# A change to a kernel

A Trainium2 kernel in Tile for eight cores. Each change is traced through the code before it is run; then its result is given, and at the end why.

## The inputs

From the reference program:

~~~python
D_MODEL = 1024
BATCH = 1
SEQ = 1024
DEPTH = 1
ML_H = 4
ML_HD = D_MODEL // 8
ML_W = ML_H * ML_HD
ML_CONV = 4
ML_CHUNK = 64
ATT_H = 8
ATT_KV = 2
ATT_HD = 64
ATT_W = ATT_H * ATT_HD
WINDOW = 128
ATT_BLOCK = WINDOW
ROPE_THETA = 10000.0
MIX_W = ML_W + ATT_W
IN_COLS = 4 * ML_W + 2 * ML_H + ATT_W + 2 * ATT_KV * ATT_HD
D_FF = 2816
FFN_CONV = 3
N_MOD = 6
RMS_EPS = 1e-6
kernel_name = "hybrid_mlstm_swa_convffn_layer"
_drawn_inputs = setup_float32
def setup_float32(seed: int = 0) -> dict:
    key = jax.random.key(0)
    ks = jax.random.split(key, 24)
    f32 = jnp.float32
    nrm = lambda k, shp, s: jax.random.normal(k, shp, f32) * s
    gain = lambda k, shp: 1.0 + 0.05 * jax.random.normal(k, shp, f32)
    L = DEPTH
    f_bias = jnp.linspace(3.0, 6.0, ML_H, dtype=f32)[None, :] + nrm(ks[7], (L, ML_H), 0.1)
    return {
        "x": nrm(ks[0], (BATCH, SEQ, D_MODEL), 1.0),
        "c": nrm(ks[1], (BATCH, D_MODEL), 1.0),
        "w_ada": nrm(ks[2], (L, D_MODEL, N_MOD * D_MODEL), 0.5 * D_MODEL ** -0.5),
        "b_ada": nrm(ks[3], (L, N_MOD * D_MODEL), 0.02),
        "pre_mix_g": gain(ks[4], (L, D_MODEL)),
        "w_in": nrm(ks[5], (L, D_MODEL, IN_COLS), D_MODEL ** -0.5),
        "ml_conv_w": nrm(ks[6], (L, ML_CONV, 2 * ML_W), ML_CONV ** -0.5),
        "ml_conv_b": nrm(ks[8], (L, 2 * ML_W), 0.02),
        "ml_i_b": nrm(ks[9], (L, ML_H), 0.1),
        "ml_f_b": f_bias,
        "ml_norm_g": gain(ks[10], (L, ML_H, ML_HD)),
        "attn_sinks": nrm(ks[11], (L, ATT_H), 1.0),
        "attn_norm_g": gain(ks[12], (L, ATT_W)),
        "w_out": nrm(ks[13], (L, MIX_W, D_MODEL), MIX_W ** -0.5),
        "post_mix_g": gain(ks[14], (L, D_MODEL)),
        "pre_ffn_g": gain(ks[15], (L, D_MODEL)),
        "w_up": nrm(ks[16], (L, D_MODEL, 2 * D_FF), D_MODEL ** -0.5),
        "ffn_conv_w": nrm(ks[17], (L, FFN_CONV, 2 * D_FF), FFN_CONV ** -0.5),
        "ffn_conv_b": nrm(ks[18], (L, 2 * D_FF), 0.02),
        "w_down": nrm(ks[19], (L, D_FF, D_MODEL), D_FF ** -0.5),
        "post_ffn_g": gain(ks[20], (L, D_MODEL)),
    }
def setup_float32(seed=0):
    import zlib
    import numpy as np
    out = dict(_drawn_inputs(seed))
    spreads = {}
    factors = {'pre_mix_g': 3.941,
     'ml_conv_b': 64.0,
     'ml_i_b': 200.0,
     'ml_norm_g': 7.908,
     'attn_sinks': 22.9,
     'attn_norm_g': 4.366,
     'post_mix_g': 4.058,
     'pre_ffn_g': 2.942,
     'ffn_conv_b': 7.449,
     'post_ffn_g': 4.208}
    for name, (base, spread) in spreads.items():
        noise = np.random.default_rng([zlib.crc32(name.encode()), seed]).standard_normal(out[name].shape)
        drawn = base * np.exp(spread * noise) if base else spread * noise
        out[name] = __import__('jax').numpy.asarray(drawn.astype(out[name].dtype))
    for name, factor in factors.items():
        out[name] = (out[name] * factor).astype(out[name].dtype)
    return out
def setup_inputs():
    return {k: jnp.asarray(v).astype(jnp.bfloat16) for k, v in setup_float32(0).items()}
~~~

## The kernel

This version passes the check below. Parts that the changes do not touch are left out, as marked.

~~~python
import math
import numpy as np
import ml_dtypes
import concourse.bass as bass
from concourse import mybir
from concourse.replica_groups import get_dma_mask_from_physical, logical_to_physical_core_id
BF = mybir.dt.bfloat16
F32 = mybir.dt.float32
I32 = mybir.dt.int32
ET = mybir.EngineType
OP = mybir.AluOpType
AF = mybir.ActivationFunctionType
AX = mybir.AxisListType
NEG = -1e30
EPS = 1e-6
LN_S = math.log(0.25 / math.sqrt(128.0))
def input_shard_spec():
    return {
        "w_down": (None, "hbm", None),
        "w_ada": (None, ("core_a", "core_b", "hbm"), None),
        "c": (None, ("core_a", "core_b", "hbm")),
    }
def _consts():
# ... lines 24 to 39 left out
    for b in range(8):
        kt[b, :, 0:128] = eye
        kt[b, :, 148:276] = rope[128 * b:128 * b + 128]
        kt[b, :, 276:404] = rope[128 * b + 128:128 * b + 256]
        am = np.where(ok & (kj >= 128) if b == 0 else ok, 0.0, NEG).astype(ml_dtypes.bfloat16)
        kt[b, :, 404:532] = am.view(np.float32)
        pc = kt[b, :, 128:148]
        pc[:, 0] = 1.0 if b > 0 else 0.0
        pc[:, 1] = 1.0 if b % 2 == 0 else 0.0
        for j in range(8):
            pc[:, 2 + j] = 1.0 if j < b else 0.0
            pc[:, 10 + j] = 0.0 if j < b else NEG
    return kt.reshape(1024, 532), bfc.astype(ml_dtypes.bfloat16)
def _peer(arm, r):
    ph = logical_to_physical_core_id(arm.logical - arm.logical % 8 + r, 0)
    me = int(arm) % 128
    return dict(pid=ph % 8, routing_id=arm.pa.rid, dma_engine_mask=get_dma_mask_from_physical(me, ph))
def _from(arm, r):
    ph = logical_to_physical_core_id(arm.logical - arm.logical % 8 + r, 0)
    return bin(get_dma_mask_from_physical(ph, int(arm) % 128)).count("1")
def kernel(tc, ins, outs):
# ... lines 61 to 65 left out
    V, S, G, T = nc.vector, nc.scalar, nc.gpsimd, nc.tensor
    dep = mybir.DependencyInfo(mybir.DependencyClass.Sync, mybir.DependencyReason.DATA)
    def x2d(n):
        a = ins[n]
        return a.rearrange("o a b -> (o a) b")
    with tc.sbuf_pool(name="sb", bufs=1) as sb, tc.psum_pool(name="ps", bufs=1) as ps:
        def st(shape, dt, name, tag=None):
            return sb.tile(shape, dt, name=name, tag=tag or name)
        def pt(shape=(128, 512), dt=F32, tag="b", bufs=4, name="pb"):
            return ps.tile(list(shape), dt, name=name, tag=tag, bufs=bufs)
        def rsqrt(y, x, bias, scale=1.0):
            t = sb.tile([128, 4], F32, name="lt", tag="lt", bufs=2)[:, 0:x.shape[1]]
            S.activation(t, x, AF.Ln, bias=bias, scale=scale)
            S.activation(y, t, AF.Exp, scale=-0.5)
        mod1 = st([128, 8, 16], F32, "mod1")
        mod2 = st([128, 8, 32], F32, "mod2")
        stall = st([128, 7, 532], BF, "stall")
        halo1 = st([128, 8, 2], BF, "halo1")
        halo2 = st([128, 8, 2], BF, "halo2")
        hxp = st([128, 8, 130], BF, "hxp")
        yr = st([128, 1024], BF, "yr")
        gath = st([128, 4, 7, 256], BF, "gath")
# ... lines 88 to 100 left out
        lnS = st([128, 1], F32, "lnS")
        hxo = st([128, 8, 130], BF, "hxo")
        vaug = st([128, 4, 129], BF, "vaug")
        va = st([128, 2, 2, 65], BF, "va")
# ... lines 105 to 109 left out
        V.memset(zr[:], 0.0)
        V.memset(hxo[:, :, 0:2], 0.0)
        V.memset(vaug[:, :, 128:129], 1.0)
        V.memset(va[:, :, :, 64:65], 1.0)
        for i in range(4):
            V.memset(Sx[i][:], 0.0)
        def ld(t, src, eng=None):
            return (eng or nc.sync).dma_start(out=t, in_=src)
        with tc.manual_schedule(engines={ET.PE, ET.Activation, ET.DVE, ET.Pool, ET.SP}), \
             tc.collective(replica_groups=[list(range(8))],
                           shared_outs=[mod1[:], mod2[:], stall[:], hxp[:], halo1[:], halo2[:], yr[:], gath[:]],
                           sems=11) as cx:
            s_m1, s_m2, s_st, s_h, s_halo, s_y, s_loc, *s_o = cx.sems
            A_ = nc.scalar
# ... lines 124 to 159 left out
            def bulk(t, src):
                d = ld(t, src)
                if len(chain) >= 3:
                    tc.add_manual_dep(d.ins, chain[-3].ins.name, dep, reason="pace")
                chain.append(d)
            wi = {}
            def load_wi(nm, lo, n):
                t = st([128, 8, n], BF, "wi_" + nm)
                wi[nm] = t
                for i in range(n // 256):
                    bulk(t[:, :, i * 256:(i + 1) * 256], win[:, :, lo + i * 256:lo + (i + 1) * 256])
            def load_main():
                load_wi("v", 1024, 512)
                for d in chain:
                    tc.add_manual_dep(d.ins, m1mm.ins.name, dep, reason="pace")
                ld(kt[:, 0:148], d_kt[bass.ds(pid * 128, 128), 0:148])
                load_wi("k", 512, 512)
                ld(kt[:, 148:532], d_kt[bass.ds(pid * 128, 128), 148:532])
                load_wi("kv", 2568, 256)
                load_wi("a", 2056, 512)
                load_wi("q", 0, 512)
            def load_main2():
                load_wi("o", 1536, 512)
                n0 = len(chain)
                for i in range(2):
                    bulk(wa2[:, i * 2048:(i + 1) * 2048], wada[:, 2048 + i * 2048:4096 + i * 2048])
                for m in smc:
                    tc.add_manual_dep(chain[n0].ins, m.ins.name, dep, reason="pace")
                for i in (2, 3, 0, 1):
                    bulk(wo[:, 2 * i:2 * i + 2, :], wov[:, 2 * i:2 * i + 2, :])
# ... lines 190 to 192 left out
            wupv = x2d("w_up").rearrange("(k p) n -> p k n", p=128)
            wu = {}
            def load_wu(j, tag):
                n = 256 if j < 5 else 128
                t = st([128, 8, 2, n], BF, f"wu{j}", tag)
                wu[j] = t
                for gv in range(2):
                    bulk(t[:, :, gv, :], wupv[:, :, bass.ds(cc_ * 1408 + gv * 2816 + j * 256, n)])
            wd = {}
            wdv = x2d("w_down").rearrange("(k p) n -> p k n", p=128)
            def load_wd(j, tag):
                n = 4 if j < 2 else 3
                t = st([128, 4, 1024], BF, f"wd{j}", tag)
                wd[j] = t
                for i in range(0, n, 2):
                    m = min(n, i + 2)
                    bulk(t[:, i:m, :], wdv[:, 4 * j + i:4 * j + m, :])
            pw = pt(tag="y")
            def fill(t, n):
                for _ in range(n):
                    T.matmul(t, warm[:, 0:128], warm[:], start=True, stop=True)
            def warmup(n):
                fill(pw[:], n)
            warmup(5)
            ce = st([128, 1], F32, "ce")
            S.activation(ce[:], cvec[:], AF.Exp, scale=-1.0)
            V.tensor_scalar_add(ce[:], ce[:], 1.0)
            V.reciprocal(ce[:], ce[:])
# ... lines 221 to 224 left out
            for j in range(16):
                mm = T.matmul(pm[:, j:j + 1], wa1[:, j * 128:(j + 1) * 128], cact[:], start=True, stop=True)
                m1mm = mm
            m1p = st([128, 16], F32, "m1p")
# ... lines 229 to 244 left out
            S.activation(junk[:], xh[:], AF.Square, accum_out=ssx[:, 0:1])
            pca = pt(dt=BF, shape=(128, 1024), tag="y")
            T.transpose(pca[:, 0:56], crA[:], ident[0:56, 0:56])
            cA = st([128, 56], F32, "cA")
# ... lines 249 to 253 left out
            def build_dq(tiles, eng):
                for i in tiles:
                    for tap in range(4):
                        c_ = tap * 8 + i
                        if eng is G:
                            G.tensor_tensor(dq[:, c_, :], ident, ccol[:, c_:c_ + 1].to_broadcast([128, 128]), OP.mult)
                        else:
                            V.tensor_scalar_mul(dq[:, c_, :], ident, ccol[:, c_:c_ + 1])
            AB1 = st([128, 16], F32, "AB1")
            V.tensor_reduce(AB1[:], mod1[:].rearrange("p r f -> p f r"), AX.X, OP.add)
            V.tensor_tensor(AB1[:], AB1[:], cA[:, 8:24], OP.add)
            V.scalar_tensor_tensor(AB1[:, 8:16], AB1[:, 8:16], 1.0, cA[:, 0:8], OP.add, OP.mult)
            phs = []
            def x_t(xs_):
                for k4 in range(2):
                    ph = pt(dt=BF, shape=(128, 1024))
                    for kk in range(4):
                        k = 4 * k4 + kk
                        T.transpose(ph[:, kk * 128:(kk + 1) * 128], xs_[:, k * 128:(k + 1) * 128], ident)
                    phs.append(ph)
            x_t(xso)
            pcc = pt(dt=BF, shape=(128, 1024), tag="y")
            T.transpose(pcc[:, 0:48], crow[0:48, :], ident[0:48, 0:48])
            ccol = st([128, 48], F32, "ccol")
            V.tensor_copy(ccol[:], pcc[:, 0:48])
            warmup(2)
            hT = st([128, 8, 256], BF, "hT", "S4")
            def h_evac(own):
                for kk in range(4):
                    for k4 in range(2):
                        k = 4 * k4 + kk
                        dst = hT[:, k, own * 128:own * 128 + 128]
                        src = phs[(0 if own else 2) + k4][:, kk * 128:(kk + 1) * 128]
                        if k4 == 0:
                            V.tensor_scalar(dst, src, AB1[:, 8 + k:9 + k], AB1[:, k:k + 1], OP.mult, OP.add)
                        else:
                            S.activation(dst, src, AF.Identity, bias=AB1[:, k:k + 1], scale=AB1[:, 8 + k:9 + k])
            h_evac(1)
            build_dq((4, 5, 6, 7), G)
# ... lines 293 to 304 left out
            V.scalar_tensor_tensor(fn[:], fr[:], -1.0, fr[:], OP.mult, OP.max)
            S.activation(ge[:], fn[:], AF.Exp, scale=-1.0)
            S.activation(ge[:], ge[:], AF.Ln, bias=1.0)
            V.tensor_scalar_mul(hT[:, :, 125:128], hT[:, :, 125:128], pc[:, 0:1])
            V.scalar_tensor_tensor(fr[:], fr[:], 0.0, ge[:], OP.min, OP.subtract)
            V.tensor_tensor_scan(Fr[:], fr[:], zr[:], 0.0, OP.add, OP.add)
            V.tensor_scalar_add(ir[:], pgs[0][0:4, 0:128], bfc_[:, 0:1])
            V.tensor_tensor(ar[:], ir[:], Fr[:], OP.subtract)
# ... lines 313 to 317 left out
            def qk_proj(base, jps=(0, 1)):
                for jp in jps:
                    pu = pt(shape=(128, 2, 256))
                    for jj in range(2):
                        j = 2 * jp + jj
                        for k in range(8):
                            T.matmul(pu[:, jj, 0:131], wi["q" if base == 0 else "k"][:, k, j * 128:(j + 1) * 128], hT[:, k, 125:256], start=k == 0, stop=k == 7)
                    i = base + 2 * jp
                    (S.copy if jp == (base == 0) else V.tensor_copy)(wie[:, i:i + 2, 0:131], pu[:, :, 0:131])
            def qk_conv(base, mm_only=False):
                pq_ = pt(shape=(128, 4, 128))
                for j in range(4):
                    i = base + j
                    T.matmul(pq_[:, j, :], crow[:], ident[:, 32 + i:33 + i].to_broadcast([128, 128]), start=True, stop=False)
                    for tap in range(4):
                        T.matmul(pq_[:, j, :], dq[:, tap * 8 + i, :], wie[:, i, tap:tap + 128], start=False, stop=tap == 3)
                if mm_only:
                    return pq_
                qk_silu(base, pq_)
            thq = []
            def qk_silu(base, pq_, both=True):
                th = sb.tile([128, 4, 128], F32, name="th", tag="rp1", bufs=1)
                S.activation(th[:], pq_[:], AF.Tanh, scale=0.5)
                if both:
                    V.scalar_tensor_tensor(qkT[:, base:base + 4, :], th[:], 1.0, pq_[:], OP.add, OP.mult)
                else:
                    thq.append(th)
            def gate_cols():
                pT_ = pt(tag="y")
                id4 = identf[0:4, 0:4]
                T.matmul(pT_[:, 12:16], Mr[:, 127:128].to_broadcast([4, 128]), id4, start=True, stop=True)
                T.matmul(pT_[:, 16:20], Fr[:, 127:128].to_broadcast([4, 128]), id4, start=True, stop=True)
                T.transpose(pT_[:, 0:4], ar[:], id4)
                T.transpose(pT_[:, 4:8], Mr[:], id4)
                T.transpose(pT_[:, 8:12], Fr[:], id4)
                return pT_
# ... lines 354 to 358 left out
            S.copy(vaug[:, :, 0:128], pv[:].rearrange("p (h d) -> p h d", h=4))
            pq4 = qk_conv(4, True)
            pT_ = gate_cols()
            T.transpose(pT_[:, 256:512].bitcast(BF)[:, 0:24], crC[:], ident[0:24, 0:24])
            GC = st([128, 20], F32, "GC")
# ... lines 364 to 367 left out
            V.tensor_tensor(wsb[:], acol, AFt[:, 0:4], OP.subtract)
            S.activation(wsb[:], wsb[:], AF.Exp, bias=lnS[:])
            stm = st([128, 532], BF, "stm")
            V.tensor_copy(stm[:, 516:532].bitcast(F32), AFt)
# ... lines 372 to 376 left out
            V.tensor_copy(cC[:], pT_[:, 256:512].bitcast(BF)[:, 0:24])
            pkv = pt(shape=(128, 2, 256))
            def kv_proj(i):
                for k in range(8):
                    T.matmul(pkv[:, i, :], hT[:, k, i * 128:(i + 1) * 128], wi["kv"][:, k, :], start=k == 0, stop=k == 7)
# ... lines 382 to 384 left out
            ktok = st([128, 512], BF, "ktok")
            pk = pt(dt=BF, shape=(128, 1024), tag="y")
            for h in range(4):
                T.transpose(pk[:, h * 128:(h + 1) * 128], qkT[:, 4 + h, :], ident)
            V.tensor_copy(ktok[:], pk[:, 0:512])
            def q_proj():
                pq = pt()
                for k in range(8):
                    T.matmul(pq[:, 0:256], hT[:, k, 128:256], wi["a"][:, k, len(pqs) * 256:(len(pqs) + 1) * 256], start=k == 0, stop=k == 7)
                pqs.append(pq)
            pqs = []
            q_proj()
            smc = []
            for i in range(2):
                pC = pt(shape=(128, 2, 256), tag="y")
                for hh in range(2):
                    h = 2 * i + hh
                    T.matmul(pC[:, hh, 0:129], ktok[:, h * 128:(h + 1) * 128], wv[:, h, :], start=True, stop=True)
                smc.append(S.copy(stm[:, i * 258:(i + 1) * 258].rearrange("p (h d) -> p h d", h=2), pC[:, :, 0:129]))
            load_main2()
            frow = st([88, 128], BF, "frow")
            fcw = x2d("ffn_conv_w")
            def load_frow():
                for tap in range(3):
                    for gv in range(2):
                        i = (tap * 2 + gv) * 11
                        ld(frow[i:i + 11, :], fcw[tap:tap + 1, bass.ds(ccg * 1408 + gv * 2816, 1408)].rearrange("o (k p) -> (o k) p", p=128), G)
                for gv in range(2):
                    i = 66 + gv * 11
                    ld(frow[i:i + 11, :], ins["ffn_conv_b"][:, bass.ds(ccg * 1408 + gv * 2816, 1408)].rearrange("o (k p) -> (o k) p", p=128), G)
            build_dq((0, 1, 2, 3), G)
            ccg = nc.gpsimd.partition_id() & 1
# ... lines 417 to 428 left out
            t1 = sb.tile([128, 2, 2, 64], F32, name="rp1", tag="rp1", bufs=1)
            t2 = sb.tile([128, 2, 2, 64], F32, name="rp2", tag="rp2", bufs=1)
            ksrc = pkv[:, :, 0:128].rearrange("p t (h d) -> p t h d", h=2)
            rb = lambda lo, n: rope[:, :, lo:lo + n].unsqueeze(2).to_broadcast([128, 2, 2, n])
            V.tensor_tensor(t1[:], ksrc, rb(0, 64), OP.mult)
            V.tensor_tensor(t2[:, :, :, 0:32], ksrc[:, :, :, 32:64], rb(64, 32), OP.mult)
            V.tensor_tensor(t2[:, :, :, 32:64], ksrc[:, :, :, 0:32], rb(96, 32), OP.mult)
            V.tensor_tensor(kr[:], t1[:], t2[:], OP.add)
            for g in range(2):
                if g:
                    q_proj()
                pq = pqs[g]
                t1 = sb.tile([128, 4, 64], F32, name="rq1", tag=f"rq1{g}", bufs=1)
                t2 = sb.tile([128, 4, 64], F32, name="rq2", tag=f"rq2{g}", bufs=1)
                qsrc = pq[:, 0:256].rearrange("p (h d) -> p h d", h=4)
                rq = lambda lo, n: rope[:, 1:2, lo:lo + n].to_broadcast([128, 4, n])
                V.tensor_tensor(t1[:], qsrc, rq(0, 64), OP.mult)
                V.tensor_tensor(t2[:, :, 0:32], qsrc[:, :, 32:64], rq(64, 32), OP.mult)
                V.tensor_tensor(t2[:, :, 32:64], qsrc[:, :, 0:32], rq(96, 32), OP.mult)
                V.tensor_tensor(qr[:, :, g, :], t1[:], t2[:], OP.add)
            kaT = st([128, 256], BF, "kaT")
            qaT = st([128, 4, 128], BF, "qaT")
            ptk = pt(dt=BF, shape=(128, 1024), tag="y")
            for i in range(2):
                T.transpose(ptk[:, i * 128:(i + 1) * 128], kr[:, i, :, :].rearrange("p g d -> p (g d)"), ident)
            S.copy(kaT[:], ptk[:, 0:256])
            psc = {}
            def masks():
                for p in range(2):
                    for g in range(2):
                        pb = pt(shape=(128, 2, 256), tag="y")
                        psc[p, g] = pb
                        T.matmul(pb[:], ident, am[:].unsqueeze(1).to_broadcast([128, 2, 256]), start=True, stop=False)
            masks()
            qk_proj(0, (0,))
            ptq = pt(dt=BF, shape=(128, 1024), tag="b")
            for i in range(4):
                T.transpose(ptq[:, i * 128:(i + 1) * 128], qr[:, i, :, :].rearrange("p g d -> p (g d)"), ident)
# ... lines 467 to 472 left out
            for (p, g), pb in psc.items():
                for ii in range(2):
                    T.matmul(pb[:, ii, :], qaT[64 * g:64 * g + 64, 2 * p + ii, :], kaT[64 * g:64 * g + 64, :], start=False, stop=ii == 1)
            for p in range(2):
                c2 = slice(2 * p, 2 * p + 2)
# ... lines 478 to 480 left out
            for p in range(2):
                for g in range(2):
                    for ii in range(2):
                        i = 2 * p + ii
                        S.activation(pr[:, g, i, :], psc[p, g][:, ii, :], AF.Exp, bias=nm[:, g, i:i + 1], scale=0.125)
            pm2 = pt()
            pq_ = qk_conv(0, True)
            pTs = st([128, 4, 2, 2, 128], BF, "pTs", "wi_kv")
            load_wu(0, None)
# ... lines 490 to 496 left out
            for i, sh in enumerate((1, 2, 4)):
                V.tensor_tensor(Sx[i + 1][:, :, 0:8], Sx[i][:, :, 0:8], Sx[i][:, :, sh:sh + 8], OP.add)
            Ax = st([128, 4, 8], F32, "Ax")
            V.tensor_tensor(Ax[:, :, 0:7], sAF[:, :, 0:4].rearrange("p j h -> p h j"), Sx[3][:, :, 0:7], OP.add)
            V.tensor_tensor(Ax[:, :, 0:7], Ax[:, :, 0:7], pc[:, 10:17].unsqueeze(1).to_broadcast([128, 4, 7]), OP.add)
            V.tensor_copy(Ax[:, :, 7:8], Sx[3][:, :, 0:1])
            Mp = st([128, 4], F32, "Mp")
# ... lines 504 to 508 left out
            def carry_i(j, eng):
                q_ = sb.tile([128, 4, 128], BF, name="qs", tag="qs", bufs=7)
                eng.tensor_tensor(q_[:], ident.unsqueeze(1).to_broadcast([128, 4, 128]), Axb[:, :, j:j + 1].to_broadcast([128, 4, 128]), OP.mult)
                qs[j] = q_
            def p_t(i, en):
                pp = pt(dt=BF, shape=(128, 1024), tag="y")
                for g in range(2):
                    for kb in range(2):
                        T.transpose(pp[:, (g * 2 + kb) * 128:(g * 2 + kb + 1) * 128], pr[:, g, i, kb * 128:(kb + 1) * 128], ident)
                (S.copy if en is S else V.tensor_copy)(pTs[:, i, :, :, :].rearrange("p g k t -> p (g k t)"), pp[:, 0:512])
            for j in (0, 1):
                carry_i(j, G)
# ... lines 521 to 527 left out
            V.tensor_tensor(esk[:], nm[:], nsk[:], OP.subtract)
            qk_silu(0, pq_, False)
            po = pt()
            def o_mm(ks):
                for k in ks:
                    T.matmul(po[:], hT[:, k, 128:256], wi["o"][:, k, :], start=k == 0, stop=k == 7)
# ... lines 534 to 536 left out
            for j in range(32):
                T.matmul(pm2[:, j:j + 1], wa2[:, j * 128:(j + 1) * 128], cact[:], start=True, stop=True)
            m2p = st([128, 32], F32, "m2p")
            V.tensor_copy(m2p[:], pm2[:, 0:32])
# ... lines 541 to 543 left out
            cx.wait_inc(s_m2, minc, acquire=[mod2[:]])
            pE = pt(shape=(128, 4, 128))
            T.matmul(pE[0:4, 0, 0:1], Mp[:], identf[:, 0:1], start=True, stop=True)
            Mpr = st([4, 1], F32, "Mpr")
            V.tensor_copy(Mpr[:], pE[0:4, 0, 0:1])
# ... lines 549 to 552 left out
            E2r = st([4, 128], BF, "E2r")
            S.activation(E2r[:], Mtr[:], AF.Exp, bias=Mpr[:, 0:1], scale=-1.0)
            V.scalar_tensor_tensor(qkT[:, 0:4, :], thq[0][:], 1.0, pq_[:], OP.add, OP.mult)
            S.activation(esk[:], esk[:], AF.Exp)
            S.activation(em2[:], em2[:], AF.Exp, scale=2.0)
            o_mm(range(4, 8))
            poa = [pt(shape=(128, 4, 128), tag="y") for _ in range(2)]
            for g in range(2):
                for i in range(4):
                    for kb in range(2):
                        T.matmul(poa[g][:, i, 0:65], pTs[:, i, g, kb, :], va[:, kb, g, :], start=kb == 0, stop=kb == 1)
            DT = st([128, 4, 128], BF, "DT")
            pD = pt(shape=(128, 4, 128))
            sel = [ident[0:4, h:h + 1].to_broadcast([4, 128]) for h in range(4)]
            T.matmul(pD[:], ident, cmask.unsqueeze(1).to_broadcast([128, 4, 128]), start=True, stop=False)
            for h in range(4):
                T.matmul(pD[:, h, :], ah[:], sel[h], start=False, stop=False)
                T.matmul(pD[:, h, :], al[:], sel[h], start=False, stop=False)
            for h in range(4):
                T.matmul(pD[:, h, :], sel[h], nMh[:], start=False, stop=False)
                T.matmul(pD[:, h, :], sel[h], nMl[:], start=False, stop=h == 3)
            for h in range(4):
                T.matmul(pE[:, h, :], sel[h], E2r[:], start=True, stop=True)
            oat = st([128, 2, 4, 64], F32, "oat")
            rd = st([128, 2, 4], F32, "rd")
            for g in range(2):
                V.tensor_tensor(rd[:, g, :], poa[g][:, :, 64], esk[:, g, :], OP.add)
            V.reciprocal(rd[:], rd[:])
            for g in range(2):
# ... lines 582 to 587 left out
            sg = st([128, 4, 128], BF, "sg")
            S.activation(sg[:], po[:].rearrange("p (h d) -> p h d", h=4), AF.Tanh, scale=0.5)
            S.preload_act_table_set("natural_log_exp_and_others")
            S.activation(DT[:], pD[:], AF.Exp, bias=lnS[:])
            ssa = st([128, 1], F32, "ssa")
            S.activation(junk[:, 0:512], oat[:].rearrange("p g i d -> p (g i d)"), AF.Square, accum_out=ssa[:])
# ... lines 594 to 596 left out
            S.mul(hcat[:, 4:8, :].rearrange("p a b -> p (a b)"), oat[:].rearrange("p g i d -> p (g i d)"), ra[:])
            G.tensor_scalar(sg[:], sg[:], 1.0, 0.5, OP.add, OP.mult)
            pS = pt()
            for h in range(4):
                T.matmul(pS[:, h * 128:(h + 1) * 128], qkT[:, 4 + h, :], qkT[:, h, :], start=True, stop=True)
            sD = st([128, 4, 128], BF, "sD")
            cst = st([128, 4, 129], BF, "cst")
            pCs = [pt(shape=(128, 2, 256)) for _ in range(2)]
            fill(pCs[1][:].rearrange("p a b -> p (a b)"), 3)
            for h in range(4):
                for j in range(7):
                    T.matmul(pCs[h // 2][:, h % 2, 0:129], qs[j][:, h, :], stall[:, j, h * 129:(h + 1) * 129], start=j == 0, stop=j == 6)
            V.tensor_tensor(sD[:], pS[:].rearrange("p (h t) -> p h t", h=4), DT[:], OP.mult)
            pN = [pt(shape=(128, 2, 256)) for _ in range(2)]
            for h in range(4):
                T.matmul(pN[h // 2][:, h % 2, 0:129], sD[:, h, :], vaug[:, h, :], start=h % 2 == 0, stop=False)
            for i in range(2):
                (S.copy if i else V.tensor_copy)(cst[:, 2 * i:2 * i + 2, :], pCs[i][:, :, 0:129])
            hcT = st([128, 8, 128], BF, "hcT", "S2c")
            yb = [slice(0, 512), slice(512, 768), slice(768, 1024)]
            py = [pt(tag="y", shape=(128, b.stop - b.start)) for b in yb]
            qs_ = [slice(256 * q, 256 * q + 256) for q in range(4)]
            pths = []
            for jp in range(2):
                pth = pt(dt=BF, shape=(128, 1024))
                for j in range(2):
                    T.transpose(pth[:, j * 128:(j + 1) * 128], hcat[:, 4 + jp * 2 + j, :], ident)
                    pths.append(pth[:, j * 128:(j + 1) * 128])
            for h in range(4):
                T.matmul(pN[h // 2][:, h % 2, 0:129], qE[:, h, :], cst[:, h, :], start=False, stop=h % 2 == 1)
            AB2 = st([128, 32], F32, "AB2")
            V.tensor_reduce(AB2[:], mod2[:].rearrange("p r f -> p f r"), AX.X, OP.add)
            G.tensor_tensor(AB2[:], AB2[:], cA[:, 24:56], OP.add)
            G.tensor_tensor(AB2[:, 0:8], AB2[:, 0:8], cC[:, 0:8], OP.mult)
            G.tensor_tensor(AB2[:, 24:32], AB2[:, 24:32], cC[:, 16:24], OP.mult)
# ... lines 632 to 640 left out
            def out_half(hf):
                for jp, en in ((0, V), (1, S)):
                    pth = pt(dt=BF, shape=(128, 1024))
                    for j in range(2):
                        k = hf * 4 + jp * 2 + j
                        T.transpose(pth[:, j * 128:(j + 1) * 128], hcat[:, k, :], ident)
                    for j in range(2):
                        k = hf * 4 + jp * 2 + j
                        if jp == 0 or hf:
                            V.tensor_scalar_mul(hcT[:, k, :], pth[:, j * 128:(j + 1) * 128], ccol[:, 40 + k:41 + k])
                        else:
                            S.mul(hcT[:, k, :], pth[:, j * 128:(j + 1) * 128], ccol[:, 40 + k:41 + k])
            def out_mm(hf):
                kq = [(hf * 4 + j, q) for j in range(4) for q in range(3)]
                for k, q in kq if hf else sorted(kq, key=lambda t: t[1]):
                    T.matmul(py[q][:], hcT[:, k, :], wo[:, k, yb[q]], start=k == 4, stop=k == 3)
            for h, hp in enumerate(pths):
                V.tensor_scalar_mul(hcT[:, 4 + h, :], hp, ccol[:, 44 + h:45 + h])
            fill(py[0][:], 2)
            out_mm(1)
            V.scalar_tensor_tensor(d2[:], ssm[:], 1.0 / 128, d2[:], OP.mult, OP.add)
            rsqrt(rm[:], d2[:], 0.0)
            for h in range(4):
# ... lines 664 to 669 left out
            T.transpose(pfr[:, 0:88], frow[:], ident[0:88, 0:88])
            fcol = st([128, 88], F32, "fcol")
            S.copy(fcol[:], pfr[:, 0:88])
            def gain_rows(gi, base, nb, cp):
                p_ = pt()
                for j in range(4):
                    r = base + nb * 4 + j
                    T.matmul(p_[:, j * 128:(j + 1) * 128], ident[0:32, r:r + 1].to_broadcast([32, 128]), m2b[:], start=True, stop=True)
                cp(G12[gi][:, nb * 512:(nb + 1) * 512], p_[:])
            G12 = [st([128, 1024], BF, f"G{i}") for i in range(2)]
# ... lines 680 to 683 left out
            ssy, ss1 = (st([128, 4], F32, n) for n in ("ssy", "ss1"))
            tt = st([128, 1024], BF, "tt", "S4b")
            hs_ = [slice(0, 512), slice(512, 1024)]
            ry, r1 = (st([128, 1], F32, n) for n in ("ry", "r1"))
            x1 = st([128, 1024], BF, "x1", "S2d")
            def sums(q, a, src):
                S.activation(junk[:, yb[q]], src, AF.Square, accum_out=a[:, q:q + 1])
                if q == 0:
                    V.tensor_scalar(a[:, 3:4], a[:, 0:1], 1.0 / 1024, EPS, OP.mult, OP.add)
                if q == 1:
                    V.scalar_tensor_tensor(a[:, 3:4], a[:, 1:2], 1.0 / 1024, a[:, 3:4], OP.mult, OP.add)
            for q in range(3):
                sums(q, ssy, py[q][:])
                V.tensor_tensor(tt[:, yb[q]], py[q][:], G12[0][:, yb[q]], OP.mult)
            rsqrt(ry[:], ssy[:, 2:3], ssy[:, 3:4], 1.0 / 1024)
            for q in range(3):
                V.scalar_tensor_tensor(x1[:, yb[q]], tt[:, yb[q]], ry[:], xo[:, yb[q]], OP.mult, OP.add)
            for q in range(3):
                sums(q, ss1, x1[:, yb[q]])
            rsqrt(r1[:], ss1[:, 2:3], ss1[:, 3:4], 1.0 / 1024)
            dg1 = st([128, 128], BF, "dg1")
            V.tensor_scalar_mul(dg1[:], ident, r1[:])
            hlast = st([128, 8, 2], BF, "hlast")
            pf = pt()
            fill(pf[:], 16)
            def h2_evac(k, src, en):
                if en is S:
                    S.activation(hxo[:, k, 2:130], src, AF.Identity, bias=AB2[:, 8 + k:9 + k], scale=AB2[:, 16 + k:17 + k])
                else:
                    V.tensor_scalar(hxo[:, k, 2:130], src, AB2[:, 16 + k:17 + k], AB2[:, 8 + k:9 + k], OP.mult, OP.add)
            for k4 in range(4):
                ph = pt()
                for kk in range(2):
                    k = k4 * 2 + kk
                    ks = slice(k * 128, (k + 1) * 128)
                    T.matmul(ph[:, kk * 128:(kk + 1) * 128], x1[:, ks], dg1[:], start=True, stop=True)
                for kk in range(2):
                    h2_evac(k4 * 2 + kk, ph[:, kk * 128:(kk + 1) * 128], S if k4 % 2 else V)
            hl = V.tensor_copy(hlast[:], hxo[:, :, 128:130])
            S.preload_act_table_set("gelu_apprx_tanh_and_others")
            def load_late():
                n0 = len(chain)
                load_wu(3, "wa2")
                load_wu(4, "wi_a")
                load_wd(2, "wi_q")
                load_wu(5, "wi_kv")
                for d in chain[n0:n0 + 3]:
                    tc.add_manual_dep(d.ins, hl.ins.name, dep, reason="pace")
            load_late()
            for arm in tc.SwitchCoreId([ET.Pool], n=128):
                me = arm.logical % 8
                cx.remote_dma(hxp[:], hxo[:], remote_sem=s_h, **_peer(arm, me ^ 1))
                if me < 7:
                    cx.remote_dma(halo1[:], hlast[:], remote_sem=s_halo, **_peer(arm, me + 1))
                if me % 2 == 1 and me < 7:
                    cx.remote_dma(halo2[:], hlast[:], remote_sem=s_halo, **_peer(arm, me + 2))
                n = 0
                if me > 0:
                    n += _from(arm, me - 1)
                if me % 2 == 1 and me > 1:
                    n += _from(arm, me - 2)
                cx.wait_inc(s_h, _from(arm, me ^ 1), acquire=[hxp[:]])
                if n:
                    cx.wait_inc(s_halo, n, acquire=[halo1[:], halo2[:]])
            for arm in tc.SwitchCoreId([ET.Pool], n=128):
                me = arm.logical % 8
                nl = sum(_from(arm, r) for r in range(me + 1, 8))
                if nl:
                    cx.wait_inc(s_loc, nl, acquire_for_writing=[stm[:]], block_collective=True)
            aT = st([128, 2, 11, 128], BF, "aT", "wi_o")
            aTo, aTp = aT[:, 0], aT[:, 1]
            yq = [pt(tag="y") for _ in range(4)]
            def up_mm(ct, hx, pu, lo, hi):
                for gv in range(2):
                    for k in range(8):
                        T.matmul(pu[:, gv, lo:hi], wu[ct // 2][:, k, gv, (ct % 2) * 128:(ct % 2) * 128 + 128], hx[:, k, lo:hi], start=k == 0, stop=k == 7)
            def act0(ct, pu):
                res = []
                for gv in range(2):
                    t0 = sb.tile([128, 128], F32, name="f0", tag="f0", bufs=6)
                    i = (4 + gv) * 11 + ct
                    S.activation(t0[:], pu[:, gv, 2:130], AF.Identity, bias=fcol[:, 66 + gv * 11 + ct:67 + gv * 11 + ct], scale=fcol[:, i:i + 1])
                    res.append(t0)
                return res
            def conv(ct, pu, t0s):
                f = lambda tap, gv: fcol[:, (tap * 2 + gv) * 11 + ct:(tap * 2 + gv) * 11 + ct + 1]
                t1s, res = [], []
                for gv in range(2):
                    t1 = sb.tile([128, 128], F32, name="f1", tag="f1", bufs=4)
                    V.scalar_tensor_tensor(t1[:], pu[:, gv, 1:129], f(1, gv), t0s[gv][:], OP.mult, OP.add)
                    t1s.append(t1)
                for gv in range(2):
                    t2 = sb.tile([128, 128], BF, name="f2", tag="f2", bufs=6)
                    V.scalar_tensor_tensor(t2[:], pu[:, gv, 0:128], f(0, gv), t1s[gv][:], OP.mult, OP.add)
                    res.append(t2)
                return res
            def gate(ct, own, res, en=G):
                gg = sb.tile([128, 128], BF, name="gg", tag="gg", bufs=3)
                S.activation(gg[:], res[0][:], AF.Gelu_apprx_tanh)
                en.tensor_tensor((aTo if own else aTp)[:, ct, :], gg[:], res[1][:], OP.mult)
            def down(ct, own, nbs=(0, 1), stop=None):
                a = aTo if own else aTp
                for nb in nbs:
                    T.matmul(yq[(0 if own else 2) + nb][:], a[:, ct, :], wd[ct // 4][:, ct % 4, nb * 512:(nb + 1) * 512],
                             start=ct == 0, stop=ct == 10 and not own if stop is None else stop)
            NE = 2
            early = []
            for ct in range(NE):
                pu = pt(shape=(128, 2, 256))
                up_mm(ct, hxo, pu, 2, 130)
                early.append((ct, pu, act0(ct, pu)))
            for nb in range(2):
                gain_rows(1, 24, nb, S.copy)
            V.tensor_copy(hxo[:, :, 0:2], halo1[:])
            V.scalar_tensor_tensor(hxp[:, :, 0:2], hlast[:], pc[:, 1:2], halo2[:], OP.mult, OP.add)
            wait = None
            for ct, pu, t0s in early:
                up_mm(ct, hxo, pu, 0, 2)
                r_ = conv(ct, pu, t0s)
                if wait:
                    gate(*wait)
                wait = (ct, True, r_)
            order = [(ct, False) for ct in range(NE)]
            for ct in range(NE, 6):
                order += [(ct, False), (ct, True)]
            order += [(ct, False) for ct in range(6, 11)] + [(ct, True) for ct in range(6, 11)]
            pend = [(ct, True) for ct in range(NE)]
            for ct, own in order:
                pu = pt(shape=(128, 2, 256))
                up_mm(ct, hxo if own else hxp, pu, 0, 130)
                t0s = act0(ct, pu)
                r_ = conv(ct, pu, t0s)
                gate(*wait, en=V if own and ct > 9 else G)
                wait = (ct, own, r_)
                if len(pend) > 2:
                    down(*pend.pop(0))
                pend.append((ct, own))
                if (ct, own) == (8, True):
                    yp = st([128, 1024], BF, "yp", "S2c")
                    V.tensor_copy(yp[:, 0:512], yq[2][:])
                    S.copy(yp[:, 512:1024], yq[3][:])
                    for arm in tc.SwitchCoreId([ET.Pool], n=128):
                        me = arm.logical % 8
                        cx.remote_dma(yr[:], yp[:], remote_sem=s_y, **_peer(arm, me ^ 1))
                        cx.wait_inc(s_y, _from(arm, me ^ 1), acquire=[yr[:]])
            gate(*wait, en=V)
            for ct, own in pend[:-1]:
                down(ct, own)
            for nb in range(2):
                T.matmul(yq[nb][:], ident, yr[:, nb * 512:(nb + 1) * 512], start=False, stop=False)
            down(*pend[-1], stop=True)
            ssf = st([128, 2], F32, "ssf")
            tf = st([128, 1024], F32, "tf", "S4b")
            bf_ = st([128, 1], F32, "bf_")
            rf = st([128, 1], F32, "rf")
            for nb in range(2):
                S.activation(junk[:, hs_[nb]], yq[nb][:], AF.Square, accum_out=ssf[:, nb:nb + 1])
                if nb:
                    V.tensor_scalar(rf[:], ssf[:, 1:2], 1.0 / 1024, bf_[:], OP.mult, OP.add)
                    G.tensor_tensor(rf[:], rf[:], mhalf[:], OP.pow)
                else:
                    V.tensor_scalar(bf_[:], ssf[:, 0:1], 1.0 / 1024, EPS, OP.mult, OP.add)
                V.tensor_tensor(tf[:, hs_[nb]], yq[nb][:], G12[1][:, hs_[nb]], OP.mult)
            ob = st([128, 1024], BF, "ob", "S2a")
            of = out.rearrange("o a b -> (o a) b")
            for q in range(4):
                V.scalar_tensor_tensor(ob[:, qs_[q]], tf[:, qs_[q]], rf[:], x1[:, qs_[q]], OP.mult, OP.add)
            for arm in tc.SwitchCoreId([ET.Pool], n=128):
                me = arm.logical % 8
                for q, s_ in enumerate(s_o):
                    if me:
                        cx.remote_dma(gath[:, q, me - 1, :], ob[:, qs_[q]], remote_sem=s_, **_peer(arm, 0))
                    else:
                        cx.wait_inc(s_, sum(_from(arm, r) for r in range(1, 8)), acquire=[gath[:, q, :, :]])
            with tc.If(pid == 0):
                nc.sync.dma_start(out=of[0:128, :], in_=ob[:])
                for q in range(4):
                    nc.sync.dma_start(out=of[128:1024, qs_[q]].rearrange("(r p) n -> p r n", p=128), in_=gath[:, q, :, :])
~~~

## The check

Each version is built for the chip and then run in the instruction-level simulator with its race detector on. The run must end, and the outputs must be finite and agree with the reference within bounds. A version can fail by a data race, a semaphore race, a deadlock, NaN or inf, wrong values, a read of memory that it has not written, or a refusal by the build. The simulator fills memory that was never written with NaN and refuses most reads of bytes that still belong to an earlier tile. Tile gives a tile its slot at its first write; tiles of one tag take their slots in the order in which the code first writes them, while other ready work may be reordered; a deadlock over slots is found when the kernel is built. The race detector takes semaphore waits and drains, with what follows from them, as order. Queue order serves between TensorE's matmuls and transposes, except in the row-tile case below; on another engine it does not order a compute instruction's write after an earlier compute instruction's read, whatever the distance. It also counts as data races, when nothing orders them, two engines on one PSUM bank and 32-partition quadrant, reads included; two matmuls from different row tiles of one tiling mode into one bank and quadrant; and two Pool instructions in which different Q7 cores both read or both write the same 16 partitions, the cores being counted from each operand's start partition. A wait on an engine's compute instruction covers its earlier compute instructions. Most reads of SBUF or PSUM bytes last written under another tensor's name are refused, padding included.

## Change 1, to the kernel above

~~~diff
--- before.py
+++ after.py
@@ -756,26 +756,28 @@
             def up_mm(ct, hx, pu, lo, hi):
                 for gv in range(2):
                     for k in range(8):
-                        T.matmul(pu[:, gv, lo:hi], wu[ct // 2][:, k, gv, (ct % 2) * 128:(ct % 2) * 128 + 128], hx[:, k, lo:hi], start=k == 0, stop=k == 7)
+                        T.matmul(pu[gv][:, gv, lo:hi], wu[ct // 2][:, k, gv, (ct % 2) * 128:(ct % 2) * 128 + 128], hx[:, k, lo:hi], start=k == 0, stop=k == 7)
             def act0(ct, pu):
                 res = []
                 for gv in range(2):
                     t0 = sb.tile([128, 128], F32, name="f0", tag="f0", bufs=6)
                     i = (4 + gv) * 11 + ct
-                    S.activation(t0[:], pu[:, gv, 2:130], AF.Identity, bias=fcol[:, 66 + gv * 11 + ct:67 + gv * 11 + ct], scale=fcol[:, i:i + 1])
+                    S.activation(t0[:], pu[gv][:, gv, 2:130], AF.Identity, bias=fcol[:, 66 + gv * 11 + ct:67 + gv * 11 + ct], scale=fcol[:, i:i + 1])
                     res.append(t0)
                 return res
             def conv(ct, pu, t0s):
                 f = lambda tap, gv: fcol[:, (tap * 2 + gv) * 11 + ct:(tap * 2 + gv) * 11 + ct + 1]
                 t1s, res = [], []
-                for gv in range(2):
+                def tap1(gv):
                     t1 = sb.tile([128, 128], F32, name="f1", tag="f1", bufs=4)
-                    V.scalar_tensor_tensor(t1[:], pu[:, gv, 1:129], f(1, gv), t0s[gv][:], OP.mult, OP.add)
+                    V.scalar_tensor_tensor(t1[:], pu[gv][:, gv, 1:129], f(1, gv), t0s[gv][:], OP.mult, OP.add)
                     t1s.append(t1)
-                for gv in range(2):
+                def tap0(gv):
                     t2 = sb.tile([128, 128], BF, name="f2", tag="f2", bufs=6)
-                    V.scalar_tensor_tensor(t2[:], pu[:, gv, 0:128], f(0, gv), t1s[gv][:], OP.mult, OP.add)
+                    V.scalar_tensor_tensor(t2[:], pu[gv][:, gv, 0:128], f(0, gv), t1s[gv][:], OP.mult, OP.add)
                     res.append(t2)
+                for op, gv in ((tap1, 0), (tap0, 0), (tap1, 1), (tap0, 1)) if pu[0] is not pu[1] else ((tap1, 0), (tap1, 1), (tap0, 0), (tap0, 1)):
+                    op(gv)
                 return res
             def gate(ct, own, res, en=G):
                 gg = sb.tile([128, 128], BF, name="gg", tag="gg", bufs=3)
@@ -790,6 +792,7 @@
             early = []
             for ct in range(NE):
                 pu = pt(shape=(128, 2, 256))
+                pu = [pu, pu]
                 up_mm(ct, hxo, pu, 2, 130)
                 early.append((ct, pu, act0(ct, pu)))
             for nb in range(2):
@@ -803,22 +806,28 @@
                 if wait:
                     gate(*wait)
                 wait = (ct, True, r_)
+            KEEP, sent = 5, False
             order = [(ct, False) for ct in range(NE)]
             for ct in range(NE, 6):
                 order += [(ct, False), (ct, True)]
             order += [(ct, False) for ct in range(6, 11)] + [(ct, True) for ct in range(6, 11)]
-            pend = [(ct, True) for ct in range(NE)]
+            pend, pendp = [(ct, True) for ct in range(NE)], []
             for ct, own in order:
+                last = (ct, own) == order[-1]
                 pu = pt(shape=(128, 2, 256))
-                up_mm(ct, hxo if own else hxp, pu, 0, 130)
-                t0s = act0(ct, pu)
-                r_ = conv(ct, pu, t0s)
-                gate(*wait, en=V if own and ct > 9 else G)
+                pus = [pu, pt(shape=(128, 2, 256)) if last else pu]
+                up_mm(ct, hxo if own else hxp, pus, 0, 130)
+                t0s = act0(ct, pus)
+                r_ = conv(ct, pus, t0s)
+                gate(*wait)
                 wait = (ct, own, r_)
-                if len(pend) > 2:
+                if len(pendp) > (0 if own and ct > 5 else 2):
+                    down(*pendp.pop(0))
+                elif len(pend) > (2 if ct < NE + 1 else KEEP):
                     down(*pend.pop(0))
-                pend.append((ct, own))
-                if (ct, own) == (8, True):
+                (pend if own else pendp).append((ct, own))
+                if own and ct > 5 and not pendp and not sent:
+                    sent = True
                     yp = st([128, 1024], BF, "yp", "S2c")
                     V.tensor_copy(yp[:, 0:512], yq[2][:])
                     S.copy(yp[:, 512:1024], yq[3][:])
~~~

### Trace

1. The diff, hunk by hunk.
 - `up_mm`, `act0`, `conv`: `pu` becomes a pair, indexed `pu[gv][:, gv, ...]`; this touches PSUM tag "b" (4 slots, one 2 KiB bank each).
 - `conv`: taps become closures `tap1`/`tap0`, with a different order when the pair holds two tiles; tags f1 (4) and f2 (6).
 - Early loop: `pu = [pu, pu]`.
 - Main loop: `KEEP`, `sent`, a second list `pendp`; the last trip takes two "b" tiles; the gate of (9, own) moves from Vector to Pool; `down` is reordered over yq[0..3] (tag "y"); the send of `yp` gets a new condition (s_y, tag S2c).

2. Are all callers of the pair converted? `up_mm`, `act0` and `conv` are called in the early loop, in the second early loop and in the main loop. The early ones carry the list `[pu, pu]` through the tuple in `early`, and the main loop passes `pus`. No printed call still hands over a bare tile. For a same-tile pair, `pu[gv][:, gv, lo:hi]` is the old operand exactly.

3. The schedule of `down`, by hand. Start: pend = 0T, 1T; pendp empty.
 - (0,F), (1,F), (2,F): no pop, since pend is 2 and the limit is 2 while ct < 3. pendp = 0F, 1F, 2F.
 - (2,T): limit 2, pop 0F. (3,F): none. (3,T): pop 1F. (4,F): none. (4,T): pop 2F; pend = 0T..4T. (5,F): 5 > 5 is false, none. (5,T): pop 3F; pend = 0T..5T, pendp = 4F, 5F.
 - (6,F): pendp 2, pend 6 > 5, pop 0T; pendp = 4F, 5F, 6F.
 - (7,F)..(10,F): pop 4F, 5F, 6F, 7F; pendp = 8F, 9F, 10F.
 - (6,T): limit 0, pop 8F. (7,T): pop 9F. (8,T): pop 10F; pendp empty, pend = 1T..8T.
 - (9,T): pop 1T. (10,T): pop 2T; pend = 3T..10T.
 - Tail: 3T..9T, the two `yr` matmuls, then 10T with `stop=True`.
 Each of 0..10 is popped once on each side, and ct 0 comes first on each side, so `start=ct==0` still opens both accumulations.

4. Does any `down` precede its gate? A gate is written one trip after its conv. The tightest pops are 9F and 10F. Gate 10F is written in trip (6,T), and 10F is popped in (8,T). 0F is gated in trip (1,F) and popped in (2,T). 10T is gated by `gate(*wait, en=V)` before the tail. Every `aT` slice is written under `aT` before TensorE reads it.

5. Could `yp` leave before yq[2], yq[3] are complete? The test `own and ct > 5 and not pendp and not sent` is first true in (8,T), after 10F was issued with `stop` true from `ct == 10 and not own`. At (6,T) pendp is 9F, 10F and at (7,T) it is 10F, so it does not fire early. `sent` stops a second send in (9,T) and (10,T). One remote DMA and one s_y wait per core remain, so the counts hold.

6. Do the yq tiles still get slots? First writes are now yq[2], yq[3] in (2,T) and yq[0], yq[1] in (6,F), where earlier the own pair came first. Tag "y" has four slots. Its printed predecessors are `py` and older tiles, all last read by `sums` and the `tt` product, ahead of this loop. No printed "y" tile is created later, and no early holder waits on an own `down`, so the swapped order makes no cycle. The tiles are full banks, so `start` in one does not touch the has_written bits of another.

7. The last trip's two tiles. pus[0] gets gv 0 columns 0:130 and pus[1] gets gv 1 columns 0:130. `act0` reads 2:130 and the taps read 1:129 and 0:128 of the same half of the same tile; the unused halves are never read, so no NaN enters. The first writes come in the order pus[0], pus[1]. The four "b" slots turn over through earlier `pu` tiles whose readers are the convs already issued, so the second tile only waits.

8. Bank conflicts there: ScalarE may read pus[1] while VectorE reads pus[0], and TensorE may write pus[1] while ScalarE reads pus[0]. The Trainium skill's PSUM page makes the collision one of the same bank and quadrant; these are separate banks since each tile fills one (2 × 256 × 4 = 2048 bytes). With one shared tile the two engines' accesses carry the dependencies of that tile, in the old order: the `else` tuple is (tap1,0), (tap1,1), (tap0,0), (tap0,1).

9. The closure order. In (tap1,0), (tap0,0), (tap1,1), (tap0,1), t1s[0] exists before tap0(0) and t1s[1] before tap0(1); `res` ends as gv 0, gv 1, which `gate` needs for gelu and multiply. tap0(0) now directly follows its producer on VectorE. The skill's VectorE page says the drain does not make such a read safe; both use the tile `t1`, whose read-after-write edge gets a semaphore, so the adjacency costs time and not correctness. f1 and f2 counts per trip are unchanged.

10. Pool. `gate(*wait)` for 9T now sits on Pool behind `cx.wait_inc(s_y, ...)` from (8,T). Does that form a ring? The peer's send needs the peer's 10F, gated on Pool at (6,T), ahead of its own wait; its `yp` copies on VectorE and ScalarE also precede the later trips. Hence each core's send goes out before that core needs gate 8T or 9T. The f2 and gg slots held by delayed gates stall only later work. Operands are SBUF, same partitions throughout, so Pool may run it and each Q7 core keeps to its own 16.

11. Longer lives of weights. wd[0] and wd[1] are now read until the tail (3T..7T). Their load calls and tags are in left-out lines. The printed tiles first written later are yp on S2c, tf on S4b and ob on S2a. yp and ob take 2 KiB per partition and tf 4 KiB, while a wd tile takes 8 KiB and the printed wd load goes to "wi_q". tf and ob are written after the tail matmuls anyway. No printed line suggests a wd tile on S2c.

12. Weighing. The accumulation sums are the same products with only their issue order changed, all starts and the finishing `yr` add stand, and slot and semaphore traces close. The riskiest access is the pair of `yp` copies from yq[2] and yq[3]; the `not pendp` test closes it, true first at (8,T) after 10F. The forecast is that the version passes, with the hidden tags of wd as the remaining doubt.

Verdict before the run: it passes the check (chance of passing: 90 in 100).

### Result

The version passed the check.

## Why change 1 passed

A near version read memory that it had not written, or went out of bounds:

~~~text
concourse.bass_interp.WorkerFailure: Worker process crashed during simulation: 1 (exit code 1), 2 (exit code 1), 3 (exit code 1), 4 (exit code 1), 5 (exit code 1), 6 (exit code 1), 7 (exit code 1), 8 (exit code 1)
Worker 1 raised RuntimeError: Attempt to read data for sbuf tensor yr_106 (id: 12) accessed memory that's uninitialized
(The other workers' errors are in this exception's `raised`, and on stderr.)
~~~

From that version to this one:

~~~diff
--- before.py
+++ after.py
@@ -822,10 +822,8 @@
                 gate(*wait)
                 wait = (ct, own, r_)
-                if len(pendp) > 2:
+                if len(pendp) > (0 if own and ct > 5 else 2):
                     down(*pendp.pop(0))
                 elif len(pend) > (2 if ct < NE + 1 else KEEP):
                     down(*pend.pop(0))
-                elif own and ct > 5 and pendp:
-                    down(*pendp.pop(0))
                 (pend if own else pendp).append((ct, own))
                 if own and ct > 5 and not pendp and not sent:
~~~

The easiest place to break was the `yp` send, because `if own and ct > 5 and not pendp and not sent:` fires only if `pendp` empties inside the loop. The line that ensures it is `if len(pendp) > (0 if own and ct > 5 else 2):`. After (10, False) `pendp` holds peer tiles 8, 9 and 10. The own trips 6, 7 and 8 pop them, so the send fires in the trip (8, True), after the last peer `down`.

The near version had `if len(pendp) > 2:` first and its draining branch last. Its trip (6, True) pops peer tile 8, leaving two. Own trips 7 to 10 then meet `pend` of length 6 against `KEEP` = 5 and pop own tiles 1 to 4. The third branch is never taken, `pendp` never empties, and neither `cx.remote_dma(yr[:], ...)` nor its `cx.wait_inc` is traced. No wait hangs, but the tail matmuls on `yr[:, nb * 512:(nb + 1) * 512]` read unwritten bytes. The message names exactly that: `yr_106`, "uninitialized".

The deciding rule, that an unwritten read is refused, is the checker's, shown by the message; the branch order is in the code. Behaviour on a chip: not run.

The trace in hindsight. Steps 3 and 5 decided it: the drain run by hand, with `not pendp` first true at (8, True). Their counts recheck.

Step 4, "The tightest pops are 9F and 10F", is false: 0F and 6F to 8F are also popped two trips after their gate, and 10T is gated directly before the tail. Its conclusion stands.

Step 6, "all last read by `sums` and the `tt` product", is true of `py` only: `sums` and `tt` never touch older "y" tiles such as `poa`, whose printed read is the `rd` sum. That read is also ahead of the loop, so the slot conclusion holds.

Step 10, "sits on Pool behind `cx.wait_inc(s_y, ...)`", is false: that call by default executes nothing and holds no engine; accesses of `yr` wait. The ring it then excludes could not arise from that call.

Step 11 rested on left-out lines for the loads of `wd[0]` and `wd[1]`; the pass settles that doubt for the simulator. Its list of printed tiles first written later also leaves out `ssf`, `bf_` and `rf`, whose tags are their own names, so nothing turns on them.

To carry over. When a send inside an unrolled loop fires on a list becoming empty, run the if/elif order by hand to the trip that empties it, since an earlier branch that is always true leaves the send out of the program and the buffer it fills unwritten.
